# A change to a kernel

A Trainium2 kernel in Tile. Each change is traced through the code before it is run; then its result is given, and at the end why.

## The inputs

From the reference program:

~~~python
D_MODEL = 1024
BATCH = 1
SEQ = 2048
DEPTH = 1
CHUNK = 64
QBLK = 128
MIX_WIDTH = D_MODEL
DIFF_QK_DIM = 64
DIFF_V_DIM = 2 * DIFF_QK_DIM
DIFF_HEADS = (MIX_WIDTH // 2) // DIFF_V_DIM
SB_DIM = 64
SB_HEADS = (MIX_WIDTH // 2) // SB_DIM
NUM_BUCKETS = 32
MAX_DISTANCE = 128
D_FF = ((8 * D_MODEL + 3 * 256 - 1) // (3 * 256)) * 256
EPS = 1e-6
DIFF_Q_COLS = DIFF_HEADS * 2 * DIFF_QK_DIM
DIFF_V_COLS = DIFF_HEADS * DIFF_V_DIM
SB_COLS = SB_HEADS * SB_DIM
IN_COLS = 2 * DIFF_Q_COLS + DIFF_V_COLS + 3 * SB_COLS
SPLIT_POINTS = (DIFF_Q_COLS, 2 * DIFF_Q_COLS, 2 * DIFF_Q_COLS + DIFF_V_COLS,
                2 * DIFF_Q_COLS + DIFF_V_COLS + SB_COLS,
                2 * DIFF_Q_COLS + DIFF_V_COLS + 2 * SB_COLS)
kernel_name = "hymba_diffattn_stickbreaking_block"
_drawn_inputs = setup_inputs
def setup_inputs(seed: int = 0) -> dict:
    key = jax.random.key(seed)
    ks = jax.random.split(key, 20)
    f32 = jnp.float32
    def gain(k, shape):
        return 1.0 + 0.05 * jax.random.normal(k, shape, f32)
    return {
        "x": jax.random.normal(ks[0], (BATCH, SEQ, D_MODEL), f32),
        "norm1_w": gain(ks[1], (DEPTH, D_MODEL)),
        "w_in": jax.random.normal(ks[2], (DEPTH, D_MODEL, IN_COLS), f32) * D_MODEL ** -0.5,
        "q_norm_w": gain(ks[3], (DEPTH, DIFF_QK_DIM)),
        "k_norm_w": gain(ks[4], (DEPTH, DIFF_QK_DIM)),
        "lambda_q1": 0.1 * jax.random.normal(ks[5], (DEPTH, DIFF_QK_DIM), f32),
        "lambda_k1": 0.1 * jax.random.normal(ks[6], (DEPTH, DIFF_QK_DIM), f32),
        "lambda_q2": 0.1 * jax.random.normal(ks[7], (DEPTH, DIFF_QK_DIM), f32),
        "lambda_k2": 0.1 * jax.random.normal(ks[8], (DEPTH, DIFF_QK_DIM), f32),
        "diff_out_norm_w": gain(ks[9], (DEPTH, DIFF_V_DIM)),
        "sb_out_norm_w": gain(ks[10], (DEPTH, SB_DIM)),
        "w_out": jax.random.normal(ks[11], (DEPTH, MIX_WIDTH, D_MODEL), f32) * MIX_WIDTH ** -0.5,
        "norm2_w": gain(ks[12], (DEPTH, D_MODEL)),
        "w_gate": jax.random.normal(ks[13], (DEPTH, D_MODEL, D_FF), f32) * D_MODEL ** -0.5,
        "w_up": jax.random.normal(ks[14], (DEPTH, D_MODEL, D_FF), f32) * D_MODEL ** -0.5,
        "w_down": jax.random.normal(ks[15], (DEPTH, D_FF, D_MODEL), f32) * D_FF ** -0.5,
        "rel_bias": 0.5 * jax.random.normal(ks[16], (NUM_BUCKETS, DIFF_HEADS), f32),
    }
def setup_inputs(seed=0):
    import zlib
    import numpy as np
    out = dict(_drawn_inputs(seed))
    spreads = {}
    factors = {'lambda_q1': 8.0, 'lambda_k2': 3.289}
    for name, (base, spread) in spreads.items():
        noise = np.random.default_rng([zlib.crc32(name.encode()), seed]).standard_normal(out[name].shape)
        drawn = base * np.exp(spread * noise) if base else spread * noise
        out[name] = __import__('jax').numpy.asarray(drawn.astype(out[name].dtype))
    for name, factor in factors.items():
        out[name] = (out[name] * factor).astype(out[name].dtype)
    return out
~~~

## The kernel

This version passes the check below. Parts that the changes do not touch are left out, as marked.

~~~python
from bisect import insort
from contextlib import ExitStack, contextmanager, nullcontext
import functools
import heapq
import math
import numpy as np
import concourse.bass as bass
import concourse.tile as tile
from concourse import mybir
from concourse.masks import make_identity
F32 = mybir.dt.float32
F16 = mybir.dt.float16
# ... lines 13 to 17 left out
PSUM = bass.MemoryType.PSUM
DRAM = bass.MemoryType.DRAM
S, D, P = 2048, 1024, 128
NT, KT, NC = S // P, D // P, S // 512
FF = 2816
NFG = FF // 256
# ... lines 24 to 32 left out
PRI = {"sc": 400, "spl": 400, "pv": 0, "fin": 0, "pm": -200, "po": 400, "pb": 400, "lw": 0, "fr": 400, "at": 200, "ox": 0, "wm": 0}
# ... lines 34 to 39 left out
QB, KB, ZB, AB, SB, PD = 4, 7, 9, 6, 3, 5
XL = (0, 4, 5, 1, 2, 6, 3)
CU = 3
# ... lines 43 to 56 left out
class Bank:
    def __init__(self, rec, pool, shape, dtype, kw):
        self.rec, self.pool, self.args, self.kw, self.tile = rec, pool, (shape, dtype), kw, None
        tag = kw.get("tag")
        self.slot = (id(pool), tag if tag is not None else kw["name"])
        self.cap = kw.get("bufs", pool.bufs if tag is not None else 1)
        self.psum = pool.psum
        self.shape, self.dtype = tuple(shape), dtype
        size = mybir.dt.size(dtype)
        n = int(np.prod(shape[1:]))
        self.idx = (np.arange(n, dtype=np.int32) * size).reshape(shape[1:])
        self.owner = np.full((2, n * size // 2), -1, np.int32)
        self.readers, self.ops, self.last, self.keep = [], {}, None, False
    def real(self):
        if self.tile is None:
            self.tile = self.pool.pool.tile(*self.args, **self.kw)
        return self.tile
    def __getitem__(self, key):
        return View(self, (0, self.shape[0]), self.idx, self.dtype, ())[key]
class View:
    def __init__(self, bank, part, idx, dtype, chain):
        self.bank, self.part, self.idx, self.dtype, self.chain = bank, part, idx, dtype, chain
# ... lines 79 to 83 left out
    def real(self):
        v = self.bank.real()
        for name, args, kw in self.chain:
            v = getattr(v, name)(*args, **kw)
        return v
    def __getitem__(self, key):
        ks = key if isinstance(key, tuple) else (key,)
        if ks == (slice(None),) and not self.chain:
            return self.step(self.part, self.idx, self.dtype, "__getitem__", (key,), {})
        a, b, _ = ks[0].indices(self.part[1] - self.part[0])
        return self.step((self.part[0] + a, self.part[0] + b), self.idx[ks[1:]], self.dtype, "__getitem__", (key,), {})
    def rearrange(self, pattern, **sizes):
        def parse(side):
            out, group = [], None
            for w in side.replace("(", " ( ").replace(")", " ) ").split():
                if w == "(":
                    group = []
                elif w == ")":
                    out.append(group)
                    group = None
                elif group is None:
                    out.append([w])
                else:
                    group.append(w)
            return out
        left, right = (parse(s)[1:] for s in pattern.split("->"))
        dims = dict(sizes)
        for g, n in zip(left, self.idx.shape):
            known = int(np.prod([dims[w] for w in g if w in dims]))
            for w in g:
                if w not in dims:
                    dims[w] = n // known
        names = [w for g in left for w in g]
        v = self.idx.reshape([dims[w] for w in names])
        order = [w for g in right for w in g]
        v = v.transpose([names.index(w) for w in order]).reshape([int(np.prod([dims[w] for w in g])) for g in right])
        return self.step(self.part, v, self.dtype, "rearrange", (pattern,), sizes)
# ... lines 121 to 138 left out
    def rearrange(self, *a, **k):
        return Far(self.home, self.ap.rearrange(*a, **k), self.box)
class Scratch:
    def __init__(self, tile, shape):
        self.tile, self.shape, self.past = tile, shape, []
    def __getitem__(self, key):
        ks = key if isinstance(key, tuple) else (key,)
        box = []
        for d, n in enumerate(self.shape):
            k = ks[d] if d < len(ks) else slice(None)
            box.append(k.indices(n)[:2] if isinstance(k, slice) else (k, k + 1))
        return Far(self, self.tile[key], box)
class Pool:
    def __init__(self, rec, pool, bufs, psum=False):
        self.rec, self.pool, self.bufs, self.psum = rec, pool, bufs, psum
    def tile(self, shape, dtype, **kw):
        if self.rec.on:
            return Bank(self.rec, self, shape, dtype, kw)
        return self.pool.tile(shape, dtype, **kw)
class Op:
    __slots__ = ("n", "eng", "ns", "calls", "deps", "key", "dma", "table", "first", "last", "left", "users", "after", "psum", "out", "at", "fin", "alts", "port")
    @property
    def ins(self):
        return self
    def real(self):
        return self.out.ins
class Engine:
    def __init__(self, rec, real, eng):
        self.rec, self.engine, self.eng = rec, real, eng
    def __getattr__(self, name):
        f = getattr(self.engine, name)
        def call(*args, **kw):
            if self.rec.probe is not None:
                ns, _, table, port = self.rec.price(self.eng, name, args, kw)
                self.rec.probe.append((self.eng, ns, (f, args, kw), table, port))
                return None
            if self.rec.on:
                return self.rec.note(self.eng, name, f, args, kw)
            return f(*map(true, args), **{k: true(v) for k, v in kw.items()})
        return call
def true(v):
    return v.real() if isinstance(v, (Bank, View, Far)) else v
def width(v):
    return int(np.prod(v.shape[1:]))
# ... lines 183 to 188 stand in the diff
            with self.tc.high_priority(k):
                yield
            return
        self.boost += k
        yield
        self.boost -= k
    @contextmanager
    def issue_after(self, op):
        if not self.on:
            with self.tc.issue_after(op.real() if isinstance(op, Op) else op):
                yield
            return
        self.behind.append(op)
        yield
        self.behind.pop()
    def either(self, ways):
# ... lines 205 to 208 left out
        op.alts = [(op.eng, op.ns, op.calls[0], op.table, op.port)] + self.probe
        self.probe = None
        return op
    def price(self, eng, name, args, kw):
        dst = args[0]
        src = args[1] if len(args) > 1 and hasattr(args[1], "shape") else dst
        if eng == "S" or name.startswith("dma"):
            size = int(np.prod(dst.shape)) * mybir.dt.size(dst.dtype)
# ... lines 217 to 219 left out
        n = max(width(dst), width(src))
        if eng == "T":
            if name == "transpose":
                return 118, None, None, False
            r = kw["rhs"]
            return width(r) / 2.4 * (4 if r.dtype == F32 else 1) + 2, None, None, False
        psum = any(isinstance(v, View) and v.bank.psum for v in args)
        if eng == "A":
            f = args[2] if name == "activation" else None
            t = 195 + 0.84 * n + (40 if f is not None else 0) + (190 if kw.get("accum_out") is not None else 0)
            return t, None, {AF.Sigmoid: "s", AF.Exp: "e"}.get(f), False
        if eng == "D":
            if name == "tensor_tensor_scan":
                return 110 + 2.29 * n, None, None, False
            if name == "tensor_tensor_reduce":
                return 300 + 1.04 * n, None, None, False
# ... lines 236 to 248 stand in the diff
            writes.append(reads.pop())
        for k, v in kw.items():
            if isinstance(v, (Bank, View, Far)):
                (writes if k == "accum_out" else reads).append(v)
        ns, dma, table, port = self.price(eng, name, args, kw)
        deps = {o.n for o in self.behind}
        psum = None
        for v in reads:
            self.touch(v, deps, None)
        for v in writes:
            self.touch(v, deps, self.ops)
            if eng == "T":
                psum = v.bank
        g = self.open
        if psum is not None and psum.last is not None:
            deps.add(psum.last.n)
        if g is not None and eng == "T" and g.psum is psum and g.ns + ns <= PIECE and max(deps, default=-1) <= g.n:
            op = g
            deps.discard(g.n)
            op.ns += ns
            op.deps |= deps
            op.calls.append((f, args, kw))
        else:
            op = Op()
            op.n, op.eng, op.ns, op.calls, op.deps, op.key = len(self.ops), eng, ns, [(f, args, kw)], deps, len(self.ops) - self.boost
            op.dma, op.table, op.psum, op.out, op.alts, op.port = dma, table, psum, None, None, port
            self.ops.append(op)
            if eng == "T":
                self.open = op
        if psum is not None:
            psum.last = op
# ... lines 280 to 290 left out
    def touch(self, v, deps, write):
        if isinstance(v, Far):
            for o, box, w in v.home.past:
                if (write is not None or w) and all(a < d and c < b for (a, b), (c, d) in zip(box, v.box)):
                    deps.add(o)
            return
        if not isinstance(v, (Bank, View)):
            return
        b = v if isinstance(v, Bank) else v.bank
        if b.ops:
            deps.add(next(iter(b.ops)))
        h, u = self.where(v)
        own = np.unique(b.owner[h][:, u])
        deps.update(int(o) for o in own if o >= 0)
        if write is not None:
            lo, hi = u.min(), u.max()
            mask = None
            for o, rh, ru, rl, rm in b.readers:
                if rm < lo or rl > hi or rh.stop <= h.start or h.stop <= rh.start or o in deps:
                    continue
                if mask is None:
                    mask = np.zeros(b.owner.shape[1], bool)
                    mask[u] = True
                if mask[ru].any():
                    deps.add(o)
    def mark(self, v, op, write):
        if isinstance(v, Far):
            v.home.past.append((op.n, v.box, write))
            return
        if not isinstance(v, (Bank, View)):
            return
        b = v if isinstance(v, Bank) else v.bank
        b.ops[op.n] = None
        h, u = self.where(v)
        if write:
            b.owner[h, u] = op.n
        else:
            b.readers.append((op.n, h, u, u.min(), u.max()))
# ... lines 329 to 358 stand in the diff
            best = None
            for w in o.alts:
                t = max(now, till[w[0]]) + w[1] * KW[w[0]]
                if w[0] != e:
                    for p in ready[w[0]]:
                        if p.key >= o.key:
                            break
                        if p.alts is None:
                            t += p.ns
                if best is None or t < best[0]:
                    best = (t, w)
            return best[1] if best[1][0] == e else None
        while events:
            now = events[0][0]
            while events and events[0][0] <= now:
                _, _, kind, o = heapq.heappop(events)
                if kind == "ready":
                    for e in {w[0] for w in o.alts} if o.alts else (o.eng,):
                        insort(ready[e], o, key=lambda o: o.key)
                elif kind == "end":
                    for b in o.last:
                        held[b] -= 1
                        if not held[b] and not b.keep:
                            room[b.slot] += 1
                    for u in o.users:
                        u.left -= 1
                        u.after = max(u.after, now + (0 if u.eng == o.eng and not u.alts else LAT[o.eng]))
                        if not u.left:
                            count += 1
                            heapq.heappush(events, (u.after, count, "ready", u))
            for e in ready:
                if till[e] > now:
                    continue
                if e == "D":
                    want = None
                for o in ready[e][:LOOK]:
                    if not can(o):
                        continue
                    w = None
                    if o.alts:
                        w = way(o, e, now)
                        if w is None:
                            continue
                    if w[4] if w else o.port:
                        if shared > now:
                            if e == "D" and want is None:
                                want = o.key
                            continue
                        if e == "P" and want is not None and want < o.key:
                            continue
                    if w:
                        o.eng, o.ns, call, o.table, o.port = w
                        o.calls = [call]
                    break
                else:
                    continue
                for b in o.first:
                    queue[b.slot].remove(b)
                    room[b.slot] -= 1
                for x in {w[0] for w in o.alts} if o.alts else (e,):
                    ready[x].remove(o)
                done.append(o)
                ns = o.ns
                if o.table is not None and o.table != table:
                    table = o.table
                    ns += 1300
                end = till[e] = now + ns
                if o.port:
                    shared = end
                if o.dma is not None:
                    ring = max(ring, now) + o.dma
                    end = max(ring, now + ns + DMA_LAG)
                o.at, o.fin = now, end
# ... lines 432 to 447 stand in the diff
    PE, ACT, DVE, POOL, SP = (Engine(rec, e, c) for e, c in ((nc.tensor, "T"), (nc.scalar, "A"), (nc.vector, "D"), (nc.gpsimd, "P"), (nc.sync, "S")))
    top = ExitStack()
    with top:
        cp = Pool(rec, top.enter_context(tc.tile_pool(name="cp", bufs=1)), 1)
        sm = Pool(rec, top.enter_context(tc.tile_pool(name="sm", bufs=8)), 8)
        dr = top.enter_context(tc.tile_pool(name="dr", bufs=1, space=DRAM))
# ... lines 454 to 465 left out
        def to16(dst, src, n, engines="ADP", psum=False):
            cost = {"A": 0.84 * n + 110, "D": (1.05 if psum else 0.53) * n + 70, "P": 1.1 * n + 80}
            if rec.on:
                ways = {"A": lambda: ACT.copy(dst, src), "D": lambda: DVE.tensor_copy(dst, src), "P": lambda: POOL.tensor_scalar(dst, src, 1.0, 0.0, op0=ALU.mult, op1=ALU.add)}
                return rec.either([ways[e] for e in engines])
            e = pick(**{k: cost[k] for k in engines})
            if e == "A":
                ACT.copy(dst, src)
            elif e == "D":
                DVE.tensor_copy(dst, src)
            else:
                POOL.tensor_scalar(dst, src, 1.0, 0.0, op0=ALU.mult, op1=ALU.add)
        def tt(dst, a_, b_, op, n, engines="DP"):
            cost = {"D": 1.15 * n + 70, "P": 2.45 * n + 80}
            if rec.on:
                ways = {"D": lambda: DVE.tensor_tensor(dst, a_, b_, op), "P": lambda: POOL.tensor_tensor(dst, a_, b_, op)}
                return rec.either([ways[e] for e in engines])
            e = pick(**{k: cost[k] for k in engines})
            (DVE if e == "D" else POOL).tensor_tensor(dst, a_, b_, op)
        def pri(k):
            def deco(f):
                @functools.wraps(f)
                def g(*args):
                    with rec.high_priority(PRI[k]) if PRI[k] else nullcontext():
                        return f(*args)
                return g
            return deco
        def nm(s):
            uid[0] += 1
            return f"{s}{uid[0]}"
        def c1(n=1, name="c"):
            t = cp.tile([P, n], F32, name=nm(name))
# ... lines 498 to 503 stand in the diff
        def times(o, a_, b_, c=None):
            DVE.tensor_scalar(o[:], a_[:], b_[:], c, op0=ALU.mult, **({} if c is None else {"op1": ALU.mult}))
        def pow2(m, r, p):
            DVE.tensor_scalar(m, m, 1.0e-18, None, op0=ALU.max)
            DVE.tensor_scalar(r.bitcast(I32), m.bitcast(I32), EXPM, EXPM, op0=ALU.bitwise_and, op1=ALU.bitwise_xor)
# ... lines 509 to 513 left out
        def absmax(dst, src):
            DVE.tensor_reduce(dst, src, op=ALU.max, axis=AX.X, apply_absolute_value=True)
        def rstd(dst, ss, mul, eps):
            n = dst.shape[-1]
            if n > 1:
                ACT.activation(dst, ss, AF.Identity, bias=eps, scale=mul)
            else:
                DVE.tensor_scalar(dst, ss, mul, eps, op0=ALU.mult, op1=ALU.add)
            POOL.tensor_tensor(dst, dst, mhalf[:, :n], ALU.pow)
        def norm_gain(src, w):
            if src is not None:
                SP.dma_start(w, src.partition_broadcast(P))
# ... lines 526 to 531 left out
        xs = Scratch(dr.tile([NT, P, 2 * D], F16, name="xs"), [NT, P, 2 * D])
        hd = Scratch(dr.tile([NT, P, D], F32, name="hd"), [NT, P, D])
        split = Scratch(dr.tile([NFG, 3, P, 7 * 2 * 512], F16, name="split"), [NFG, 3, P, 7 * 2 * 512])
        xcd = [Scratch(dr.tile([7, P, 4, D], F16, name=f"xcd{h}"), [7, P, 4, D]) for h in range(2)]
        ms = Scratch(dr.tile([NT, P, KT, 256], F16, name="ms"), [NT, P, KT, 256])
# ... lines 537 to 540 left out
        def across(dst, pt, cols, where=None):
# ... lines 542 to 570 left out
        def split_weight(hi, lo, st, n, sW, engines="P"):
# ... lines 572 to 583 left out
        def norm_tile(xf, xn, wgt, junk=None):
# ... lines 585 to 589 left out
        def x_ops(xn, xt, half, j, bufs, engines="ADP", tte="DP"):
# ... lines 591 to 611 left out
        pp = Pool(rec, pjs.enter_context(tc.tile_pool(name="pp", bufs=2, side="right")), 2)
        with ExitStack() as ph1:
# ... lines 614 to 616 left out
            s16p = Pool(rec, ph1.enter_context(tc.tile_pool(name="s16p", bufs=1)), 1)
# ... lines 618 to 645 left out
            r_1, p_1, _ = norm_gain(None, w1[:, :D])
            @pri("lw")
            def load_w(g, st=None):
                first = st is not None
# ... lines 650 to 682 left out
            def proj_tile(G, xt):
# ... lines 684 to 686 left out
                for kt in range(KT):
                    for xi, wi in ((0, 0), (0, 1), (1, 0)):
                        last = PE.matmul(pj[:, :384], lhsT=xv[:, xi, kt, :], rhs=G["w"][:, wi, kt, :], start=n == 0, stop=n == 23)
# ... lines 690 to 694 left out
            def proj_turned(G, xt, pq, pv, r):
                xv = xt[:].rearrange("p (s k n) -> p s k n", s=2, k=KT)
                for c in range(3):
                    n = 0
                    for kt in range(KT):
                        for xi, wi in ((0, 0), (0, 1), (1, 0)):
                            w_, x_ = G["w"][:, wi, kt, 128 * c : 128 * c + 128], xv[:, xi, kt, :]
                            o = pv[:, P * r : P * r + P] if c == 2 else pq[:, 256 * c + P * r : 256 * c + P * r + P]
                            last = PE.matmul(o, lhsT=x_ if c == 2 else w_, rhs=w_ if c == 2 else x_, start=n == 0, stop=n == 23)
# ... lines 704 to 744 left out
            def split_psum(hi, lo, src, n, sc=2.0 ** -11):
                if rec.on:
                    rec.either([lambda: ACT.mul(hi, src, sc), lambda: DVE.tensor_scalar(hi, src, sc, None, op0=ALU.mult)])
                elif pick(A=0.84 * n + 60, D=1.05 * n + 70) == "A":
# ... lines 749 to 754 left out
            def proj_out(g, G, pj, B, t):
                st, v, raw = B
                j = t % 4
                if g < 4:
                    split_psum(v[:, j, :P], v[:, j, P:], pj[:, 256:384], 128)
                    if rec.on:
                        rec.either([lambda: ACT.mul(raw[:, j, :], pj[:, :256], 2.0 ** -11), lambda: DVE.tensor_scalar(raw[:, j, :], pj[:, :256], 2.0 ** -11, None, op0=ALU.mult)])
                    elif pick(A=270, D=335) == "A":
# ... lines 763 to 773 left out
            def proj_batch(g, G, B):
                st, v, raw = B
                qT, kT = new_qk()
                if g < 4:
                    rq = raw[:].rearrange("p t (c e) -> p t c e", e=64)
                    sq = st[:].rearrange("p c t s e -> p (c t s e)")[:, :2048].bitcast(F32)
                    ACT.activation(sq.rearrange("p (t c e) -> p t c e", t=4, c=4), rq, AF.Square)
                    note("A", 950)
                    ss = sm.tile([P, 16], F32, tag="ss", bufs=2, name=nm("ss"))
                    DVE.tensor_reduce(ss[:], sq.rearrange("p (c e) -> p c e", e=64), op=ALU.add, axis=AX.X)
# ... lines 784 to 790 stand in the diff
                    for o in range(2):
                        src = rq[:, :, 2 * o : 2 * o + 2, :]
                        d = st[:, 2 * o : 2 * o + 2].rearrange("p c t s e -> p t c s e")
                        to16(d[:, :, :, 0, :], src, 512)
                        tt(d[:, :, :, 1, :], src, d[:, :, :, 0, :], ALU.subtract, 512)
                for T, c in ((qT[:, 2:4], 0), (kT[:], 2)):
                    SP.dma_start_transpose(T.rearrange("p c t n -> p (c t) n"), st[:, c : c + 2].rearrange("p c t s e -> p (c t s e)"))
                for o in (0, 64):
                    SP.dma_start(qT[o : o + 64, 0:2].rearrange("p c t n -> p (c t n)"), qT[64 - o : 128 - o, 2:4].rearrange("p c t n -> p (c t n)"))
                G["q"].append(qT)
                G["k"].append(kT)
            def proj(g, G, fresh=None, t0=0):
                for t in range(t0, NT):
                    if fresh is not None:
                        feed(t)
                        xt = ahead.pop(0)
                    else:
                        xt = pp.tile([P, 2 * D], F16, tag="xt", bufs=3, name=nm("xt"))
                        SP.dma_start(xt[:], xs[t])
                    if t % 4 == 0:
                        v = sp.tile([P, 4, 256], F16, tag="v", bufs=KB, name=nm("v"))
                        G["v"].append(v)
                    if g >= 4 and t % 8 == 0:
                        G["r"].append(bias[:].rearrange("p h n -> p (h n)") if (g, t) in ((5, 0), (6, 8)) else pp.tile([P, 4, 256], F32, tag="raw", name=nm("vr"))[:].rearrange("p t n -> p (t n)"))
                    if turned(g):
                        if t % 4 == 0:
                            qT, kT = new_qk()
                            G["q"].append(qT)
                            G["k"].append(kT)
                        if t % 2 == 0:
                            pq, pv_ = (psj.tile([P, 512], F32, tag="pj", name=nm("pj")) for _ in range(2))
# ... lines 822 to 826 left out
                        if t == NT - 1:
# ... lines 828 to 831 left out
                        st = pp.tile([P, 4, 4, 2, 64], F16, tag="st", name=nm("st"))
# ... lines 833 to 851 left out
                    aT = pp.tile([P, 4, 4, 2, 64], F16, tag="st", name=nm("aT"))[:].rearrange("p c t s e -> p (c t) (s e)")
# ... lines 853 to 894 left out
            def score_chunk(G, sc, i, q, m, w):
                terms = ((2 + m, m), (m, m))
                for o, (a_, b_) in enumerate(terms):
                    last = PE.matmul(sc[:, : 128 * w].rearrange("p (t n) -> p t n", n=P), lhsT=G["q"][i // 4][:, a_, i % 4, :], rhs=G["k"][q][:, b_, 0:w, :], start=o == 0, stop=o == len(terms) - 1)
# ... lines 899 to 907 left out
            def diff_attn(g, G):
# ... lines 909 to 960 left out
                def values(i, aTs, ssum):
                    r, k = fq(g, i)
                    if r == 0:
                        ypd[0] = ps.tile([P, 512], F32, tag="yp", name=nm("yp"))
                    yp = ypd[0]
                    for q, (b, n, aT) in enumerate(aTs):
                        pv(G, yp, P * r, aT, b, n, 0, 128, r == 0 and q == 0, r == k - 1 and q == len(aTs) - 1)
                    if r == k - 1:
                        finish(g, G, i, k, yp, ssum)
                held = []
# ... lines 971 to 981 left out
            def sb_attn(g, G):
                last = {}
# ... lines 984 to 986 left out
                def stage_a(i, m, b):
# ... lines 988 to 990 left out
                    carry = 0.0 if b == i // 8 else last[m][:, 0:1]
# ... lines 992 to 998 left out
                    for c in range((n - 1) // 512, -1, -1):
# ... lines 1000 to 1014 left out
                        carry = om[:, lo : lo + 1]
# ... lines 1016 to 1021 left out
                                aT = pp.tile([P, 4, 4, 2, 64], F16, tag="st", name=nm("aT"))[:].rearrange("p c t s e -> p (c t) (s e)")
# ... lines 1023 to 1058 left out
                done = 0
# ... lines 1060 to 1078 left out
            def fresh(t):
                if t < 3:
                    xf, xn = xpre[t], z4()
                else:
                    xf, xn = z4(), z4()
# ... lines 1084 to 1187 left out
            def load_wo(n):
# ... lines 1189 to 1196 left out
                else:
                    hi, lo = (z4()[:, :1024].bitcast(F16) for _ in range(2))
                sts = [z4(), z4()]
                for q, st in enumerate(sts):
                    SP.dma_start(st[:, :D].rearrange("p (k n) -> p k n", k=4), a["w_out"][0, 512 * q : 512 * q + 512, 256 * n : 256 * n + 256].rearrange("(k p) n -> p k n", p=P))
                rW, pW, ko = c1(), c1(), c1()
                sW = weight_scale([st[:, :D] for st in sts], rW[:], pW[:], psj.tile([P, 512], F32, tag="pj", name=nm("osc")), hi[:, :D].bitcast(mybir.dt.bfloat16))
                for q, st in enumerate(sts):
# ... lines 1205 to 1207 left out
                for z in (hi, lo):
                    z.bank.keep = True
                wos.append([z.rearrange("p (k n) -> p k n", k=KT) for z in (hi, lo)])
                kos.append(ko)
            w2 = bias[:].rearrange("p h n -> p (h n)")
            def out_proj():
                for t in range(NT):
                    mt = pp.tile([P, 2 * D], F16, tag="xt", bufs=3, name=nm("mt"))[:].rearrange("p (k n) -> p k n", k=KT)
                    with rec.high_priority(PRI["wm"]) if PRI["wm"] else nullcontext():
                        mts.append(SP.dma_start(mt, ms[t]))
                    if t in spare:
                        xf = spare[t].bitcast(F32)
                    else:
                        xf = pp.tile([P, 4, 4, 2, 64], F16, tag="st", name=nm("xf"))[:].rearrange("p c t s e -> p (c t s e)").bitcast(F32)
                    SP.dma_start(xf, x[t * P : (t + 1) * P, :])
                    for h in range(2):
                        po = psj.tile([P, 512], F32, tag="pj", name=nm("po"))
                        for n in range(2):
                            q = 0
                            sl = slice(256 * n, 256 * n + 256)
                            for kt in range(KT):
                                for xi, wi in ((0, 0), (0, 1), (1, 0)):
                                    PE.matmul(po[:, sl], lhsT=mt[:, kt, P * xi : P * xi + P], rhs=wos[2 * h + n][wi][:, kt, :], start=q == 0, stop=q == 23)
                                    q += 1
# ... lines 1232 to 1244 stand in the diff
                    held[:] = [z4(), z4()]
                xn = held[t % 2]
                norm_tile(xf, xn[:, :D], w2)
                for h in range(2):
                    ACT.copy(xn[:, 512 * h : 512 * h + 512], transposed(xn, 512 * h)[:])
                note("D", 1150)
                note("A", 1000)
                if t % 2 == 1:
                    for _ in x_ops([z[:, :D].rearrange("p (d n) -> p d n", d=2) for z in held], z4()[:, :D].rearrange("p (d n) -> p d n", d=2), t // 8, t % 8 // 2, lambda: s16p.tile([P, 2048], F16, tag="s16", bufs=SB, name=nm("x16"))[:]):
                        pass
            op = out_proj()
            outs = 0
            advance(NT - LAG0)
            for g in range(NG):
                advance(NT * g + (5 if g >= 4 else 4))
                for fr, i in (diff_attn if g < 4 else sb_attn)(g, Gs[g]):
                    advance(max(NT * g + min(4 * (i // 4 + 1) + (g >= 4), NT), int(NT * (g + 1 + fr) - (LAG * (1 - LF * fr * (g == NG - 1)) if g else LAG0 + (LAG - LAG0) * fr))))
# ... lines 1262 to 1280 stand in the diff
                if pst_n[0] % 4:
                    return ps2.tile([P, 512], F32, tag="b", bufs=6, name=nm(t))
                return psj.tile([P, 512], F32, tag="pj", name=nm(t))
            r_2, p_2, r_24 = rp2
            scales = {}
# ... lines 1286 to 1299 stand in the diff
            unsaved = []
            def store(n):
                while len(unsaved) > n:
# ... lines 1303 to 1312 stand in the diff
                for _ in load_ffn(*args):
                    pass
            def load_ffn(half, fg, names, W):
                eng = "ADP" if fg == 0 else WE
                sc = scales.setdefault(fg, {})
                for nme in names:
                    if half == 1:
# ... lines 1320 to 1322 left out
                        late = nme == "d" and fg == NFG - 1
                        w16 = (fd if nme == "d" and not late else fw).tile([P, 7, 2, 512], F16, tag="wd" if nme == "d" and not late else "wgu", bufs=2, name=nm("w" + nme))
                        SP.dma_start(w16[:].rearrange("p o s n -> p (o s n)"), split[fg, "gud".index(nme)])
                        W[nme] = w16
                        continue
                    st = stage(fg, nme)
                    yield
                    r, p, sW = c1(), c1(), c1()
                    sq = fw.tile([P, 2048], BF16, tag="sq", bufs=1, name=nm("sq"))
                    if nme == "d":
# ... lines 1333 to 1337 left out
                    w16 = (fd if nme == "d" else fw).tile([P, 7, 2, 512], F16, tag="wd" if nme == "d" else "wgu", bufs=2, name=nm("w" + nme))
                    pt = pst("fsc")
                    def columns(m):
                        with behind():
                            for k in range(KT):
                                PE.matmul(pt[:, :256], lhsT=ones[:], rhs=sq[:, 256 * k : 256 * k + 256], start=k == 0, stop=k == KT - 1)
                        DVE.tensor_reduce(m, pt[:, :256], op=ALU.max, axis=AX.X)
                    scale_end((lambda m: across(m, pt, cols, behind())) if nme == "d" else columns, r[:], p[:], True, sW)
                    sc[nme] = (r, p, sW)
                    sW = sc[nme][2]
                    tte = "DP" if fg == 0 else "P"
                    sx = fw.tile([P, 512], F32, tag="sx", bufs=1, name=nm("sx"))
# ... lines 1350 to 1405 left out
            def quad(wv, X, tag, bufs, c11, hooks):
                def at(n):
                    hooks(n)
                def cst():
                    return fp.tile([P, 512], F32, tag=tag, bufs=bufs, name=nm(tag))
# ... lines 1411 to 1492 left out
            def down(half, units, hs, last, hook=None):
# ... lines 1494 to 1499 left out
                def ust():
                    return fp.tile([P, 512], F32, tag="cu", bufs=CU, name=nm("cu"))
                def acc(dst, po, src):
                    DVE.scalar_tensor_tensor(dst, po[:], kd[:], src, op0=ALU.mult, op1=ALU.add)
                def first(j):
# ... lines 1505 to 1508 left out
                for j in range(4):
# ... lines 1510 to 1539 left out
                    tt(c21, c21, u3[:], ALU.add, 512, ae)
                    tt(c22, c22, u3[:], ALU.add, 512, ae)
                    for q in range(2):
                        t = 8 * half + 2 * j + q
                        SP.dma_start(out[t * P : (t + 1) * P, :] if last else hd[t], hs[j][q][:])
            def build_x():
                w2f, xa, xb, xt = (hp.tile([P, D], F32, tag="hs", bufs=4, name=nm("bx")) for _ in range(4))
                SP.dma_start(w2f[:], a["norm2_w"].partition_broadcast(P))
                DVE.tensor_scalar(w2f[:], w2f[:], r_24[:], None, op0=ALU.mult)
                b16 = fd.tile([P, 7, 2, 512], F16, tag="wd", bufs=2, name=nm("b16"))[:].rearrange("p o s n -> p (o s n)")
# ... lines 1550 to 1554 left out
                for j in (2, 3):
                    for q, z in enumerate((xa, xb)):
                        rows.append(SP.dma_start(z[:], hd[8 + 2 * j + q]))
# ... lines 1558 to 1564 left out
                            with behind():
                                for k in range(4):
                                    PE.transpose(tr[:, P * k : P * k + P], z[:, 512 * h + P * k : 512 * h + P * k + P], id32[:])
                            ACT.copy(z[:, 512 * h : 512 * h + 512], tr[:])
                        note("A", 1000)
                    yield
# ... lines 1571 to 1596 stand in the diff
                    next(ticks, None)
            tick(1)
            load_now(0, 0, "d", W)
            steps = [(h, f) for h in range(2) for f in range(NFG)]
            units = []
            hs = None
            chains = {}
            late_at = ((5, 9, 10, 11, 12, 13, 14), (3, 7, 8, 9, 10, 11, 12))
            for i, (half, fg) in enumerate(steps):
                if i == NFG:
                    load_x(1, XL)
                due = (len(units) == 2 and i + 1 < len(steps)) or (fg == 0 and units)
# ... lines 1609 to 1613 left out
                def go(key, n=1):
                    for _ in range(n):
                        next(chains.get(key, iter(())), None)
                def start(key, *args):
                    chains[key] = load_ffn(*args)
                    go(key)
# ... lines 1620 to 1622 left out
                def in_gate(s):
# ... lines 1624 to 1626 left out
                    elif s < 5:
                        go("u")
                    elif s == 5:
                        go("u", 9)
                        if more and i > 0:
                            start("d", half, fg, "d", W)
# ... lines 1633 to 1635 left out
                def in_up(s):
                    if s < 3:
                        go("g")
                    elif s == 3:
# ... lines 1640 to 1643 left out
                    elif s < 6:
                        go("d")
                    elif s == 6:
# ... lines 1647 to 1650 left out
                sg = gate(W, X, in_gate)
                if not more:
                    load_now(half, fg, "d", W)
                if due:
                    down(dh, units, hs, dh != half, lambda: go("g"))
                    units = []
                act = up(W, X, sg, in_up, not more)
                if more and steps[i + 1][0] == 1:
                    go("u", 9)
                units.append((W, act))
# ... lines 1661 to 1666 stand in the diff
    import concourse.bacc as bacc
    from concourse.bass_utils import run_bass_kernel_spmd
    nc = bacc.Bacc("TRN2", target_bir_lowering=False, num_devices=1)
    arrays, aps = {}, {}
    for name in _INS:
# ... lines 1672 to 1682 left out
~~~

## The check

Each version is built for the chip and then run in the instruction-level simulator with its race detector on. The run must end, and the outputs must be finite and agree with the reference within bounds. A version can fail by a data race, a semaphore race, a deadlock, NaN or inf, wrong values, a read of memory that it has not written, or a refusal by the build. The simulator fills memory that was never written with NaN and refuses most reads of bytes that still belong to an earlier tile. Tile gives a tile its slot at its first write; tiles of one tag take their slots in the order in which the code first writes them, while other ready work may be reordered; a deadlock over slots is found when the kernel is built.

## Change 1, to the kernel above

~~~diff
--- before.py
+++ after.py
@@ -183,6 +183,7 @@
 class Recorder:
     def __init__(self, tc):
         self.tc, self.on, self.ops, self.boost, self.behind, self.open, self.probe = tc, False, [], 0, [], None, None
+        self.base, self.room, self.till, self.ring, self.table, self.shared = 0, {}, dict.fromkeys("TADPS", 0.0), 0.0, None, 0.0
     @contextmanager
     def high_priority(self, k):
         if not self.on:
@@ -236,13 +237,13 @@
             if name == "memset":
                 return 100 + 0.5 * n, None, None, n > 16
             if n <= 16:
-                return 200, None, None, False
+                return 220, None, None, False
             if name in ("tensor_copy", "tensor_scalar"):
                 return (290 if kw.get("accum_out") is not None else 150) + (1.05 if psum else 0.55) * n, None, None, not psum
             return 180 + 1.07 * n, None, None, not psum and name != "tensor_reduce"
         if n <= 16:
             return (420 + 165 * n if name == "tensor_tensor" else 400), None, None, False
-        return (min(190 + 1.91 * n, 430 + 1.45 * n) if name == "tensor_tensor" else 165 + 0.9 * n), None, None, True
+        return (190 + 1.91 * n if name == "tensor_tensor" else 165 + 0.9 * n), None, None, True
     def note(self, eng, name, f, args, kw):
         writes, reads = [args[0]], [v for v in args[1:] if isinstance(v, (Bank, View, Far))]
         if name == "tensor_tensor_reduce":
@@ -329,30 +330,39 @@
         if b not in self.banks:
             self.banks[b] = None
     def start(self):
-        self.on, self.ops, self.banks = True, [], {}
+        self.on, self.base, self.banks, self.open = True, len(self.ops), {}, None
     def order(self):
-        ops = self.ops
-        for o in ops:
+        ops, base = self.ops, self.base
+        new = ops[base:]
+        for o in new:
             o.deps.discard(o.n)
-            o.users, o.left, o.first, o.last, o.after = [], len(o.deps), [], [], 0.0
-        for o in ops:
+            o.users, o.first, o.last, o.after = [], [], [], 0.0
+            o.left = sum(d >= base for d in o.deps)
+        for o in new:
             for d in o.deps:
-                ops[d].users.append(o)
-        queue, room, held = {}, {}, {}
+                if d >= base:
+                    ops[d].users.append(o)
+                else:
+                    o.after = max(o.after, ops[d].fin)
+        queue, room, held = {}, self.room, {}
         for b in sorted(self.banks, key=lambda b: next(iter(b.ops))):
-            b.first = ops[next(iter(b.ops))]
-            b.first.first.append(b)
+            n = next(iter(b.ops))
+            if n < base:
+                continue
+            ops[n].first.append(b)
             queue.setdefault(b.slot, []).append(b)
-            room[b.slot] = b.cap
+            room.setdefault(b.slot, b.cap)
             held[b] = len(b.ops)
             for o in b.ops:
                 ops[o].last.append(b)
-        events = [(0.0, n, "ready", o) for n, o in enumerate(ops) if not o.left]
+        events = [(o.after, n, "ready", o) for n, o in enumerate(new) if not o.left]
         heapq.heapify(events)
-        count = len(ops)
+        count = len(new)
         ready = {e: [] for e in "TADPS"}
-        till = dict.fromkeys(ready, 0.0)
-        ring, table, done, shared, want = 0.0, None, [], 0.0, None
+        till, ring, table, shared, want, done = self.till, self.ring, self.table, self.shared, None, []
+        for e, t in till.items():
+            count += 1
+            heapq.heappush(events, (t, count, "idle", e))
         def can(o):
             return all(b in queue[b.slot][: room[b.slot]] for b in o.first)
         def way(o, e, now):
@@ -432,16 +442,15 @@
                 count += 2
                 heapq.heappush(events, (now + ns, count - 1, "idle", e))
                 heapq.heappush(events, (end, count, "end", o))
-        assert len(done) == len(ops), (len(done), len(ops), [(e, [(o.n, o.calls[0][0].__name__) for o in r[:3]]) for e, r in ready.items()])
-        self.span = now
+        assert len(done) == len(new), (len(done), len(new), [(e, [(o.n, o.calls[0][0].__name__) for o in r[:3]]) for e, r in ready.items()])
+        self.ring, self.table, self.shared, self.span = ring, table, shared, now
         return done
     def issue(self):
         done = self.order()
         self.on = False
-        with self.tc.manual_schedule():
-            for o in done:
-                for f, args, kw in o.calls:
-                    o.out = f(*map(true, args), **{k: true(v) for k, v in kw.items()})
+        for o in done:
+            for f, args, kw in o.calls:
+                o.out = f(*map(true, args), **{k: true(v) for k, v in kw.items()})
 def block(tc, a, out):
     nc = tc.nc
     rec = Recorder(tc)
@@ -498,6 +507,7 @@
             return t
         id32 = cp.tile([P, P], F32, name="id32")
         make_identity(nc, id32[:])
+        top.enter_context(tc.manual_schedule())
         rec.start()
         mhalf = c1(16, "mh")
         DVE.memset(mhalf[:], -0.5)
@@ -784,7 +794,7 @@
                     rs = sm.tile([P, 16], F32, tag="rs", bufs=2, name=nm("rs"))
                     rstd(rs[:], ss[:], 2.0 ** -16 / 64, G["epsk"][:])
                     rsb = rs[:].rearrange("p (t c) -> p t c", c=4).unsqueeze(3).to_broadcast([P, 4, 4, 64])
-                    DVE.tensor_tensor(rq, rq, rsb, ALU.mult)
+                    tt(rq, rq, rsb, ALU.mult, 1024)
                     note("D", 2300)
                     gb = gk[:].unsqueeze(1).unsqueeze(1).to_broadcast([P, 4, 2, 64])
                     tt(rq[:, :, 2:4, :], rq[:, :, 2:4, :], gb, ALU.mult, 512)
@@ -1232,13 +1242,14 @@
                             xl = xf[:, 512 * h + 256 * n : 512 * h + 256 * n + 256]
                             DVE.scalar_tensor_tensor(xl, po[:, sl], kos[2 * h + n][:], xl, op0=ALU.mult, op1=ALU.add)
                     note("D", 1400)
-                    SP.dma_start(hd[t], xf)
                     if t >= 12:
+                        late.append((hd[t], xf))
                         yield
                         continue
+                    SP.dma_start(hd[t], xf)
                     post(t, xf)
                     yield
-            held = []
+            held, late = [], []
             @pri("ox")
             def post(t, xf):
                 if t % 2 == 0:
@@ -1262,19 +1273,20 @@
                     while g == NG - 1 and len(wos) == 4 and outs < Gs[g].get("fin", 0) and (outs + 2) * (outs + 3) / 272 < fr - LO:
                         next(op)
                         outs += 1
-            while outs < 12:
+            while outs < NT:
                 next(op)
                 outs += 1
             rec.issue()
         with ExitStack() as ph2:
-            ps2 = ph2.enter_context(tc.tile_pool(name="ps2", bufs=2, space=PSUM, reuse_waits="tile"))
-            fw = ph2.enter_context(tc.tile_pool(name="fw", bufs=2, reuse_waits="tile"))
+            rec.start()
+            ps2 = Pool(rec, ph2.enter_context(tc.tile_pool(name="ps2", bufs=2, space=PSUM, reuse_waits="tile")), 2, True)
+            fw = Pool(rec, ph2.enter_context(tc.tile_pool(name="fw", bufs=2, reuse_waits="tile")), 2)
             xops = {}
             def open_x(os):
                 for o in os:
-                    xops[o] = ph2.enter_context(tc.tile_pool(name=f"xp{o}", bufs=1, reuse_waits="tile"))
+                    xops[o] = Pool(rec, ph2.enter_context(tc.tile_pool(name=f"xp{o}", bufs=1, reuse_waits="tile")), 1)
             open_x(XL[:6])
-            fd = ph2.enter_context(tc.tile_pool(name="fd", bufs=2, reuse_waits="tile"))
+            fd = Pool(rec, ph2.enter_context(tc.tile_pool(name="fd", bufs=2, reuse_waits="tile")), 2)
             pst_n = [0]
             def pst(t):
                 pst_n[0] += 1
@@ -1286,14 +1298,14 @@
             rows = []
             front = [None]
             def behind():
-                return tc.issue_after(front[0]) if front[0] is not None else nullcontext()
+                return rec.issue_after(front[0]) if front[0] is not None else nullcontext()
             stages = fw.tile([P, 2, 2048], F32, name="stages", bufs=1)
             turn = [0]
             def stage(fg, nme):
                 st = stages[:, turn[0]]
                 turn[0] ^= 1
                 f0 = 256 * fg
-                with tc.issue_after(rows[1].ins) if (fg, nme) == (1, "u") else nullcontext():
+                with rec.issue_after(rows[1].ins) if (fg, nme) == (1, "u") else nullcontext():
                     fetch(st, f0, nme)
                 store(0)
                 return st
@@ -1303,10 +1315,11 @@
                     dst, w16 = unsaved.pop(0)
                     SP.dma_start(dst, w16[:].rearrange("p o s n -> p (o s n)"))
             def fetch(st, f0, nme):
+                q = ACT if f0 == 0 and nme != "d" else SP
                 if nme == "d":
                     SP.dma_start(st.rearrange("p (f n) -> p f n", f=2), a["w_down"][0, f0 : f0 + 256, :].rearrange("(f p) n -> p f n", p=P))
                 else:
-                    SP.dma_start(st.rearrange("p (k n) -> p k n", k=KT), a["w_gate" if nme == "g" else "w_up"][0, :, f0 : f0 + 256].rearrange("(k p) n -> p k n", p=P))
+                    q.dma_start(st.rearrange("p (k n) -> p k n", k=KT), a["w_gate" if nme == "g" else "w_up"][0, :, f0 : f0 + 256].rearrange("(k p) n -> p k n", p=P))
             ones = fw.tile([P, P], BF16, name="ones", bufs=1)
             DVE.memset(ones[:], 1.0)
             def load_now(*args):
@@ -1571,26 +1584,24 @@
                     yield from x_ops([d2(z) for z in (xa, xb)], d2(xt), 1, j, bufs, "AP", "DP")
             W = {}
             X = [None] * 7
-            def load_x(half, os):
+            def load_x(half, os, q=SP):
                 for o in os:
                     X[o] = xops[o].tile([P, 4, 2, 4, P], F16, tag=f"X{o}", name=nm("X"))
-                    SP.dma_start(X[o][:].rearrange("p t s k n -> p (t s k n)"), xcd[half][o].rearrange("p t n -> p (t n)"))
+                    q.dma_start(X[o][:].rearrange("p t s k n -> p (t s k n)"), xcd[half][o].rearrange("p t n -> p (t n)"))
             level()
             load_now(0, 0, "g", W)
-            load_x(0, XL[:3])
-            next(op)
-            next(op)
+            load_x(0, XL[:3], ACT)
             load_now(0, 0, "u", W)
-            load_x(0, XL[3:6])
-            next(op)
-            next(op)
-            for _ in op:
-                pass
+            load_x(0, XL[3:6], ACT)
+            for dst, xf in late:
+                SP.dma_start(dst, xf)
+            rec.issue()
             pjs.close()
+            rec.start()
             open_x(XL[6:])
             load_x(0, XL[6:])
-            fp = ph2.enter_context(tc.tile_pool(name="fp", bufs=2, reuse_waits="tile"))
-            hp = ph2.enter_context(tc.tile_pool(name="hp", bufs=1, reuse_waits="tile"))
+            fp = Pool(rec, ph2.enter_context(tc.tile_pool(name="fp", bufs=2, reuse_waits="tile")), 2)
+            hp = Pool(rec, ph2.enter_context(tc.tile_pool(name="hp", bufs=1, reuse_waits="tile")), 1)
             ticks = build_x()
             def tick(n):
                 for _ in range(n):
@@ -1661,6 +1672,7 @@
                 if not more:
                     down(half, units, [load_hs(half, 0, True)], True)
                 W = Wn
+            rec.issue()
 _INS = ["x", "norm1_w", "w_in", "q_norm_w", "k_norm_w", "lambda_q1", "lambda_k1", "lambda_q2", "lambda_k2",
         "diff_out_norm_w", "sb_out_norm_w", "w_out", "norm2_w", "w_gate", "w_up", "w_down", "rel_bias"]
 def kernel(**inputs):
~~~

### Trace

1. Hunks in order.
- `Recorder.__init__`: persistent `base, room, till, ring, table, shared`.
- `price`: the D small-op cost and the Pool tensor_tensor cost change.
- `start`/`order`: `ops` is kept across segments; only `ops[base:]` is ordered; `room` and the clocks persist.
- `issue`: its `manual_schedule` moves to `top`.
- `proj_batch`: the `rq` multiply may go to Pool.
- `out_proj`: stores of t >= 12 go into `late`; all 16 trips run before the first issue.
- Phase 2: `ps2, fw, xp*, fd, fp, hp` become recorded Pools; `behind`/`stage` use `rec.issue_after`.
- `fetch`/`load_x`: some DMAs move to the ACT queue.
- Three segments now exist: up to the first `rec.issue()`, then g0/u0/X loads plus late stores, then the rest after `pjs.close()`.

2. Costs. `price` only moves modelled time, which changes the chosen order but not the dependencies. On its own it is harmless.

3. Op numbering. First `start`: `ops` is empty, so `base` is 0 and the first order sees everything. Second: `base = len(self.ops)`; `op.n` stays `len(self.ops)`, so `ops[d]` still indexes correctly. `o.left = sum(d >= base ...)` counts only new dependencies, and an old one feeds `o.after` through `fin`, which the first order set. `self.open` is cleared, so a PE op cannot merge into an issued one. Numbering closes.

4. Idle events. `till` carries old engine times and an "idle" event is pushed for each, so an engine busy past the first event is visited again. The kind "idle" matches neither branch, and its `o` slot holds an engine letter that is not used. Closed.

5. `proj_batch`: `tt(rq, rq, rsb, ALU.mult, 1024)`. Both inputs and the output are F32 in SBUF (`raw`, `rs`), with no PSUM operand, so Pool is legal. The same View is passed to both alternatives and dependencies are drawn once. Closed by `rec.either`.

6. ACT queue DMAs. The Trainium skill names SP and ACT as the two hardware-descriptor queues, so `q.dma_start` on ACT is legal. `price` returns a DMA cost where `name.startswith("dma")`. The name `late` inside `load_ffn` is a local of that function and does not collide with the outer list.

7. `late` and the `st` slots. For t = 12..15 `xf` is either `spare[t]` or a `pp` tile of tag "st" with two slots. If none of the four were in `spare`, tiles 14 and 15 would need the slots of 12 and 13 before the store of 12 is recorded. The contents of `spare` are left out, so this stays open and carries little weight.

8. The room count across segments. Question: when a tile is first written in one segment and read in the next, does the recorder keep its slot? The lines:
`held[b] = len(b.ops)` for banks whose first op is in this segment,
`held[b] -= 1; if not held[b] and not b.keep: room[b.slot] += 1`,
and `room = self.room`, which persists. At the issue of segment 2, `b.ops` holds only the ops recorded so far. Later readers do not exist yet. So a tile's slot is returned as soon as its segment-2 ops end.

In segment 3 the same bank has `n < base`, so `continue`: it gets no `held` entry and takes nothing from `room`. Only `keep` would prevent this, and the printed code sets it on the `wos` banks (`z.bank.keep = True`) only. No printed line sets it on X or weight tiles.

9. Tiles that cross from segment 2 to 3. `load_x(0, XL[:3], ACT)` and `load_x(0, XL[3:6], ACT)` first-write X0, X4, X5, X1, X2, X6, in pools with `bufs=1`. Each bank has one op in segment 2, its load. That ends, `held` goes 1 to 0, and `room` for tag `X0` goes 0 to 1. Their readers, `gate(W, X, in_gate)` and `up(W, X, ...)` for the eleven steps of half 0, are all in segment 3. `load_now(0,0,"g")` and `"u"` likewise give two "wgu" tiles (`bufs=2`) whose room returns to 2.

10. Segment 3 run by hand for X. At i = 11, `load_x(1, XL)` records the second X0 tile. Its dependencies: `xcd[1][0]` through `Scratch.past`, written by `x_ops` of half 1. The t = 8..11 part was done in segment 1, the rest is `build_x`, ticked from the start of the segment and recorded before i = 11. A new Bank has no owner or reader in common with the first X0 Bank, so no dependency on the half-0 matmuls is drawn.

`can(o)` asks whether b is in `queue[slot][:room]`; with room 1 it is first in the queue and passes. SP is chosen greedily: the first op in `ready[e][:LOOK]` that can go. A larger key only loses to other SP ops that are ready at that moment. Weight loads for fg 2..10 wait on `stages` readers, so SP goes idle and takes the half-1 X load once `build_x` has written `xcd[1]`, with half-0 steps still ahead.

11. What Tile then meets. `issue` emits `done` in that order under `manual_schedule`. The second X0 tile's first write stands on SP before later SP loads `fetch(st, f0, nme)` for the remaining half-0 weights. That write needs X0's only slot, whose holder is still read by PE in the gate and up of fg up to 10. Those matmuls need weights whose stage DMAs sit behind the blocked load on the same SP queue. The chain is: X load waits for PE readers, PE waits for weights, weights wait for SP, SP waits on the X load. This is a cycle over slots.

12. Does a printed line break it? Could the exact time of `build_x`'s last write put the X load after all half-0 weight loads? Some ticks are unseen, so X alone is not fully certain. The weights show the same fault earlier: the room for "wgu" is back at 2 while g0 and u0 are still held. The next weight chain, continued in `in_up` through `go("g")`, may be ordered on ACT, DVE or Pool ahead of gate and up work that those engines owe fg 0. An engine that waits at its first write blocks its later evacuations. With six X tiles, two weight tiles and perhaps `st`, an order free of the cycle looks unlikely.

13. Other items. `stages` crosses segments as a single Bank, so its readers and owners are tracked, and it closes. `rows[1].ins` is an Op that returns itself, so `rec.issue_after` accepts it. The View methods needed by unseen phase-2 code are left out.

14. Weighing. Numbering, queues and operands close. The slot count is lost at the segment boundary, so the recorder orders new tiles of full tags before the last readers of the old ones. The first visible outcome is forecast as a deadlock over slots found at the build. A refused read of a displaced tile is the second candidate, and the `st` question of step 7 leans to the same kind.

Verdict before the run: it deadlocks (chance of passing: 22 in 100).

### Result

The version deadlocked.

~~~text
DeadlockException: Deadlock detected!
Tile X3612_22721 (needed by I-22722, InstDMACopy from kernel.py::453) is waiting for a slot of tag 'X0' of pool 'xp0' (bufs=1); all of that tag's slots are held by X2895_21947.
Tile wd3010_22928 (needed by I-22929, InstTensorScalarPtr from kernel.py::453) is waiting for a slot of tag 'wd' of pool 'fd' (bufs=2); all of that tag's slots are held by b162914_22307, wd2920_22223.
If the tiles on a line above must be live at the same time, raise bufs= for their tag or give some of them another tag.
  line 1691, in kernel: with tile.TileContext(nc, schedule_with_timeline_sim=True) as tc:
~~~

## Trying a fix

Steps 8 to 11 found it: X3612_22721 is the half-1 load, issued while X2895_21947, loaded in segment 2, still holds `xp0`'s only slot. The `wd` line, with wd2920 and b162914 held, is likely its consequence behind SP. A repair can recharge unkept crossing banks and count their new ops, for every tag including `wgu`.

~~~diff
--- before.py
+++ after.py
@@ -349,10 +349,13 @@
             n = next(iter(b.ops))
             if n < base:
-                continue
-            ops[n].first.append(b)
-            queue.setdefault(b.slot, []).append(b)
-            room.setdefault(b.slot, b.cap)
-            held[b] = len(b.ops)
-            for o in b.ops:
+                if not b.keep:
+                    room[b.slot] -= 1
+            else:
+                ops[n].first.append(b)
+                queue.setdefault(b.slot, []).append(b)
+                room.setdefault(b.slot, b.cap)
+            live = [o for o in b.ops if o >= base]
+            held[b] = len(live)
+            for o in live:
                 ops[o].last.append(b)
         events = [(o.after, n, "ready", o) for n, o in enumerate(new) if not o.left]
~~~

Segment 3 now starts with room 0 for the six loaded X tags and for `wgu`, so a second tile waits for the last recorded reader of the first. Kept banks were never returned and are not charged again. A bank that skips a segment remains uncounted there, and tighter room could trip the assertion on `len(done)` through the `LOOK` window. The `wd` wait might also prove independent. These risks look smaller than the fault removed. Chance of passing: 68 in 100.

The patched version passed the check.

The pass confirms that charging crossing banks again removes both waits, so the `wd` wait needed no repair of its own; its path behind SP remains a guess. It does not test each tag apart, and nothing was run on a chip. The patch cures the fault that the message reports and keeps all three segments. It holds back the first write of a tile whose tag has no free slot. A bank that skips a segment in which its tag gets another tile would still need mending. So would a crossing bank whose tag gets another tile in the segment where its recorded ops end: the slot still counts as free for the rest of that segment.

## Why change 1 failed

Rule, from the code: a slot may count as free only after the last op that uses its tile, in whatever segment that op stands. A slot returned before then must be charged again before the next segment that places another tile of its tag is ordered, and no other tile may have been given it in between.

Before change 1 there was one recorded segment, and phase 2 was not recorded, so `order` never placed its tiles. The `wos` tiles, which `out_proj` still read after that segment, were held by `z.bank.keep = True`.

On a chip. The build stops while the instructions are being ordered, so no program exists and nothing reaches a chip.

The trace in hindsight. The forecast was right and reached the real cause. Steps 8 to 10 decided it: the early return of the slot, the skipped bank, and the second X0 load moved ahead. `NFG` is 2816 / 256 = 11, and the X order 0, 4, 5, 1, 2, 6 recounts.

Step 12 is right that the code returns the g and u slots early, and the patched version charges both again. A deadlock over them is not shown: the message names tags `X0` and `wd`, not `wgu`.

Step 11's path through the stage loads is a guess. The second waiter shown is an `InstTensorScalarPtr` on `wd`, not a stage DMA.

Step 7 rested on the unseen contents of `spare`. The patched version has the same `late` lines, so they did not stop that build.

To carry over. When a recorder that schedules a kernel is split into several issued segments with slot counts kept between them, check for each tile written in one segment and read in a later one that its slot does not count as free while those later reads are still to come.
